# A change to a kernel

A Trainium2 kernel in raw Bass. Each change is traced through the code before it is run; then its result is given, and at the end why.

## The inputs

From the reference program:

~~~python
D_MODEL = 1024
BATCH = 1
SEQ = 256
DEPTH = 2
CTX_LEN = 256
GRID_W = 64
N_HEADS = 8
HEAD_DIM = 64
ATT_W = N_HEADS * HEAD_DIM
WIN_ROWS = 8
WIN_COLS = 16
HY_W = 512
HY_ORDER = 2
HY_SHORT = 3
HY_EMB = 33
HY_BANDS = (HY_EMB - 1) // 2
HY_FILT = 64
HY_DECAY_TARGET = 1e-2
HY_FAST_PCT = 0.3
HY_SLOW_PCT = 1.5
HY_MAX_DECAY = math.log(HY_DECAY_TARGET) / HY_FAST_PCT
HY_MIN_DECAY = math.log(HY_DECAY_TARGET) / HY_SLOW_PCT
HY_DECAY_SHIFT = 0.05
PROJ_W = 3 * ATT_W + 3 * HY_W + 2 * D_MODEL
D_FF = 2816
N_EXPERTS = 8
TOP_K = 2
N_DENSE = (DEPTH + 1) // 2
N_MOE = DEPTH // 2
N_MOD = 6
EPS = 1e-6
kernel_name = "hybrid_na_hyena_moe_dit_block"
_drawn_inputs = setup_inputs
def setup_inputs(seed: int = 0) -> dict:
    key = jax.random.key(seed)
    ks = jax.random.split(key, 32)
    f32 = jnp.float32
    def nrm(k, shape, s):
        return s * jax.random.normal(k, shape, f32)
    D = D_MODEL
    return {
        'x': nrm(ks[0], (BATCH, SEQ, D), 1.0),
        'c': nrm(ks[1], (BATCH, D), 1.0),
        'ctx': nrm(ks[2], (BATCH, CTX_LEN, D), 1.0),
        'c_ctx': nrm(ks[3], (D,), 1.0),
        'w_mod': nrm(ks[4], (DEPTH, D, N_MOD * D), 0.5 * D ** -0.5),
        'b_mod': nrm(ks[5], (DEPTH, N_MOD * D), 0.02),
        'norm1_g': 1.0 + nrm(ks[6], (DEPTH, D), 0.02),
        'norm2_g': 1.0 + nrm(ks[7], (DEPTH, D), 0.02),
        'w_in': nrm(ks[8], (DEPTH, D, PROJ_W), D ** -0.5),
        'rpb': nrm(ks[9], (DEPTH, N_HEADS, 2 * WIN_ROWS - 1, 2 * WIN_COLS - 1), 0.1),
        'hy_conv_w': nrm(ks[10], (DEPTH, HY_SHORT, 3 * HY_W), HY_SHORT ** -0.5),
        'hy_conv_b': nrm(ks[11], (DEPTH, 3 * HY_W), 0.02),
        'hy_w1': nrm(ks[12], (DEPTH, HY_EMB, HY_FILT), HY_EMB ** -0.5),
        'hy_b1': nrm(ks[13], (DEPTH, HY_FILT), 0.1),
        'hy_w2': nrm(ks[14], (DEPTH, HY_FILT, HY_FILT), HY_FILT ** -0.5),
        'hy_b2': nrm(ks[15], (DEPTH, HY_FILT), 0.1),
        'hy_w3': nrm(ks[16], (DEPTH, HY_FILT, HY_ORDER * HY_W), 0.05 * HY_FILT ** -0.5),
        'hy_freq': 1.0 + nrm(ks[17], (DEPTH, 2, HY_FILT), 0.02),
        'hy_bias': nrm(ks[18], (DEPTH, HY_ORDER, HY_W), 0.5),
        'w_pa': nrm(ks[19], (DEPTH, ATT_W, D), ATT_W ** -0.5),
        'w_pb': nrm(ks[20], (DEPTH, HY_W, D), HY_W ** -0.5),
        'w_o': nrm(ks[21], (DEPTH, D, D), D ** -0.5),
        'ffn_w1': nrm(ks[22], (N_DENSE, D, D_FF), D ** -0.5),
        'ffn_w3': nrm(ks[23], (N_DENSE, D, D_FF), D ** -0.5),
        'ffn_w2': nrm(ks[24], (N_DENSE, D_FF, D), D_FF ** -0.5),
        'moe_router': nrm(ks[25], (N_MOE, D, N_EXPERTS), D ** -0.5),
        'moe_w1': nrm(ks[26], (N_MOE, N_EXPERTS, D, D_FF), D ** -0.5),
        'moe_w3': nrm(ks[27], (N_MOE, N_EXPERTS, D, D_FF), D ** -0.5),
        'moe_w2': nrm(ks[28], (N_MOE, N_EXPERTS, D_FF, D), D_FF ** -0.5),
        'final_g': 1.0 + nrm(ks[29], (D,), 0.02),
    }
def setup_inputs(seed=0):
    import zlib
    import numpy as np
    out = dict(_drawn_inputs(seed))
    spreads = {}
    factors = {'norm1_g': 6.966,
     'norm2_g': 15.917,
     'rpb': 48.185,
     'hy_conv_b': 8.0,
     'hy_b1': 3.435,
     'hy_b2': 2.899,
     'hy_freq': 8.0,
     'final_g': 8.87}
    for name, (base, spread) in spreads.items():
        noise = np.random.default_rng([zlib.crc32(name.encode()), seed]).standard_normal(out[name].shape)
        drawn = base * np.exp(spread * noise) if base else spread * noise
        out[name] = __import__('jax').numpy.asarray(drawn.astype(out[name].dtype))
    for name, factor in factors.items():
        out[name] = (out[name] * factor).astype(out[name].dtype)
    return out
~~~

## The kernel

This version passes the check below. Parts that the changes do not touch are left out, as marked.

~~~python
import math
from contextlib import ExitStack
import numpy as np
import concourse.bass as bass
from concourse import mybir
F32 = mybir.dt.float32
R32 = mybir.dt.float32r
U32 = mybir.dt.uint32
ALU = mybir.AluOpType
ACT = mybir.ActivationFunctionType
AX = mybir.AxisListType.X
P = 128
D = 1024
DK = D // P
L = 256
# ... lines 16 to 24 left out
NE = 8
BLK = 256
NB = FF // BLK
NFFT = 384
BINS = 128
HALF = 64
# ... lines 31 to 44 left out
MRING = 4
# ... lines 46 to 57 left out
CAP, GRP = 96, 32
PASSES = 3
ROUNDS = 3
FF_W = (256, 256, 192)
# ... lines 62 to 66 left out
LONG_FROM = len(SHORT)
# ... lines 68 to 72 left out
for e_ in range(8):
    SEQ += [(e_, "up1", 0), (e_, "up3", 0)] + [(e_ - 1, "down", 2)] * (e_ > 0)
    SEQ += [(e_, "up1", 1), (e_, "up3", 1), (e_, "down", 0), (e_, "up1", 2), (e_, "up3", 2), (e_, "down", 1)]
SEQ.append((7, "down", 2))
def units_of(kind, r):
    return 3 if kind == "down" and r == 2 else 4
def rows_before(e):
    return sum(CAP - GRP * (p in SHORT) for p in range(e))
FIRST = {s_: sum(units_of(*q_[1:]) for q_ in SEQ[:i_]) for i_, s_ in enumerate(SEQ)}
N_EXPERT_UNITS = sum(units_of(*q_[1:]) for q_ in SEQ)
def unit_bases():
    base, n = [{}, {}], 0
    for l in range(2):
        stages = [("u", U_U), ("qkv", QKV_U), ("merge", MERGE_U), ("wo", WO_U)]
        if l == 0:
            stages += [("up", UP_U), ("down", DOWN_U)]
# ... lines 89 to 92 left out
def build(nc, t, out):
    base, n_units = unit_bases()
    top = ExitStack()
    with top:
        def sem(name):
            return top.enter_context(nc.semaphore(name))
        def sb(stack, name, shape, dt=F32):
            return stack.enter_context(nc.sbuf_tensor(name, shape, dt))
        with ExitStack() as instead_of_x:
            first_row = sb(instead_of_x, "token_rows_a", [P, 2, D])
            second_row = sb(instead_of_x, "token_rows_b", [P, 2, D])
        with ExitStack() as instead_of_rows:
# ... lines 105 to 110 stand in the diff
            a = SMALL_AT[name]
            ap = small[:, a:a + dict(SMALL)[name]]
            return ap.rearrange(spec, **sizes) if spec else ap
        cvec = part_of("cc", "p (k s) -> p k s", s=2)
        ident = part_of("ident")
        bmod = part_of("b_mod")
# ... lines 117 to 132 left out
        mrow = rs[:, 0:BLK]
# ... lines 134 to 136 left out
        PS = top.enter_context(nc.psum_tensor("psum", [P, 8, 512], F32))
# ... lines 138 to 159 left out
        UV = place("hyena_v", 27, [P, 4, TOK])
# ... lines 161 to 195 left out
        S = place("scores", 75, [P, 2, TOK])
# ... lines 197 to 239 left out
        selT = at("scatter", 30, [P, 1, L], R32)
        XT = at("x_tokens", 133.5, [P, 2, D])
        YO = at("expert_out", 104, [P, D])
        gate_rows = at("gate2_rows", 141.5, [P, D])
        final_rows = at("final_rows", 145.5, [P, D])
# ... lines 245 to 252 left out
        row_root = at("row_roots", 161.9375, [P, 2])
# ... lines 254 to 262 left out
        sil = at("expert_silu", 149.5, [P, ROUNDS, BLK])
        G = at("gathered", 152.5, [P, DK, 3, CAP])
        sel = at("select", 24, [P, 2, NE, CAP], R32)
# ... lines 266 to 294 left out
        a_on, a_ot, a_hi, a_lo = (sem("a_" + s) for s in ("on", "ot", "hi", "lo"))
        a_bias = sem("a_bias")
        a_rb = sem("a_rb")
        g_sig, g_part = sem("gate_b_sig"), sem("gate_b_part")
        half_done, half_hi, half_lo = (sem("half_" + s) for s in ("done", "hi", "lo"))
# ... lines 300 to 306 stand in the diff
        flag_ready = sem("flag_ready")
        order_ready = sem("order_ready")
        r_cnt = sem("r_cnt")
        p_sel = sem("p_sel")
        e_in = [sem(f"e_in{n}") for n in range(RING)]
        e_use, e_silu, e_mid, e_t = (sem("e_" + s) for s in ("use", "silu", "mid", "turned"))
        z_d, e_y = sem("z_down"), sem("e_out")
        y_gated, y_high, y_low, sc_pe, sc_ev = (sem("scatter_" + s) for s in ("gated", "hi", "lo", "pe", "ev"))
        x_pe, x_act, x_dve, gate_ready = (sem("x_" + s) for s in ("turned", "act", "dve", "gate_diag"))
        p_tr, p_selT = sem("p_tr"), sem("p_selT")
        rows_sent, row_ready, final_in = (sem("row_" + s) for s in ("sent", "index", "final"))
        row_in = [[sem(f"row_in{c_}{j_}") for j_ in range(2)] for c_ in range(2)]
        t_sq, t_sum, t_bias, t_root = (sem("t_" + s) for s in ("sq", "sum", "bias", "root"))
# ... lines 320 to 331 left out
        for l in range(2):
            n += 2 * (l == 0)
            for name, count in (("u", U_U), ("qkv", QKV_U), ("merge", 0), ("wo", WO_U)) + \
                    ((("up", 0), ("down", DK)) if l == 0 else ()):
# ... lines 336 to 352 left out
        def done_at(g, e, kind, r):
            return unit_at(g, e, kind, r) + units_of(kind, r)
        def rounds(g, e):
            return 2 if g == 0 and e in SHORT else ROUNDS
        def slots(g, e):
            return GRP * rounds(g, e)
        def scattered_by_pe(g, e):
            return g > 0 or e == NE - 1
        def scatters_before(g, e):
            return 1 + NE * (g - 1) + e if g else 0
        def sel_turned(g, e):
            return selTs[:, e, :] if g else selT[:, 0, :]
        ALL_SCATTERS = 1 + NE * (PASSES - 1)
# ... lines 366 to 386 left out
        def down_part(g, e, rr, q):
            rows = slice(GRP * q, GRP * (q + 1))
# ... lines 389 to 396 left out
        def _(sp):
# ... lines 398 to 409 left out
            for l in range(2):
                b = base[l]
                if l == 0:
# ... lines 413 to 423 left out
                    for u in range(2, U_U):
                        for n in range(MRING if u < LATE_TRIP else 0):
                            sp.wait_ge(md_pe, MRING * (u - 1) + n + 1)
                            if u == 2 and n == MRING - 1:
                                sp.wait_ge(f_dv, 4)
# ... lines 429 to 431 left out
                else:
                    with sp.Fori(0, U_U // 2) as i:
                        for s in range(2):
                            free(b["u"] + 2 * i + s)
                            sp.wait_ge(n_pe, 8 * 2 + pooled[2])
# ... lines 437 to 447 left out
                for n in range(WO_U):
                    if n == 2 and l == 0:
                        sp.wait_ge(unit_done, b["wo"])
                        sp.wait_ge(m_sum, 4)
# ... lines 452 to 455 left out
                if l == 0:
                    with sp.Fori(0, NB) as i:
# ... lines 458 to 460 left out
                    def down_loads(i):
                        for s in range(2):
                            free(b["down"] + 2 * i + s)
                            load(0, s, raw[:, s, 0:11 * P], unit(t["ffn_w2"], 2 * i + s))
                    with sp.Fori(0, DK) as i:
                        down_loads(i)
            sp.wait_ge(unit_done, base[1]["wo"])
            sp.wait_ge(m_lo, 8)
            for n in range(MRING):
                sp.dma_start(mslot(1, MTRIPS - 1, n), t["w_mod"][1][MOD_U - MRING + n]).then_inc(m2_in[n], 16)
            def expert_unit(w, e, u):
                return w[bass.ds(e, 1), u].rearrange("o p c -> (o p) c") if e is not None else w[0, u]
            def experts(g):
                at_place_of = {0: None}
                for e, kind, r in SEQ:
                    if e not in at_place_of:
                        if e == 1 and g == 0:
                            sp.wait_ge(order_ready, 1)
                        at_place_of[e] = sp.value_load(order_i[0:1, e:e + 1], min_val=0, max_val=NE - 1)
                    who = at_place_of[e]
                    for u in range(units_of(kind, r)):
                        n = unit_at(g, e, kind, r) + u
                        if n >= RING:
                            sp.wait_ge(e_use, n - RING + 1)
                        elif n == LATE_MOD_SLOT:
                            sp.wait_ge(md_pe, MOD_U + MRING)
                        elif n == EARLY_SLOTS:
                            sp.wait_ge(lo_done, n_units)
                            sp.wait_ge(unit_done, n_units)
                        if kind == "down":
                            into, src = ering[n % RING][:], expert_unit(t["moe_w2"], who, 4 * r + u)
                        elif r < 2:
                            into, src = ering[n % RING][:], expert_unit(t["moe_" + kind], who, 4 * r + u)
                        else:
                            into, src = ering[n % RING][:, 0:8 * FF_W[2]], expert_unit(t["moe_" + kind + "_rest"], who, u)
                        sp.dma_start(into, src).then_inc(e_in[n % RING], 16)
            experts(0)
            sp.wait_ge(flag_ready, 1)
# ... lines 499 to 508 stand in the diff
            def load(dst, src, s):
                pool.dma_start(dst, src).then_inc(s, 16)
            load(small[:], t["small"], consts_in)
            def dft_loads():
                load(dftf[:], t["dftf"], dft_in)
# ... lines 514 to 528 left out
            for l in range(2):
                if l == 1:
                    load(srows[:], t["cond_rows"], rows_in)
                    load(dftks[1][:], t["dftk"], tap_in[1])
                    pool.wait_ge(unit_done, base[0]["down"])
# ... lines 534 to 555 left out
            pool.wait_ge(rows_sent, 16 * (NE - 1))
# ... lines 557 to 561 left out
        def _(act):
            A = nc.scalar.activation
            def hi(u, s, half, n=2048):
# ... lines 565 to 567 left out
                A(WH[:, s, 0:n], raw[:, s, 0:n], ACT.Copy).then_inc(hi_done, 1)
            def gate_hi(u, i, j):
# ... lines 570 to 575 left out
                A(to, of, ACT.Copy).then_inc(hi_done if j else half_hi, 1)
# ... lines 577 to 579 left out
            def norm_square(q, k):
# ... lines 581 to 586 left out
                A(sq[:, slot, c0:TOK], X[:, k, c0:TOK], ACT.Square).then_inc(n_sq, 1)
# ... lines 588 to 616 left out
            for l in range(2):
# ... lines 618 to 744 left out
                for i in range(4):
# ... lines 746 to 755 left out
                    A(sg[:, :, c0:TOK], PS[:, bank:bank + 2, c0:TOK] if i else att_gates(l), ACT.Tanh, scale=0.5).then_inc(m_sig, 1)
                    merge_hi(8 + 2 * i + 3)
                    act.wait_ge(m_sum, 4 * l + i + 1)
                    A(MH[:, 2 * i:2 * i + 2, c0:TOK], sg[:, :, c0:TOK], ACT.Identity, scale=0.5).then_inc(m_hi, 1)
# ... lines 760 to 768 left out
                if l == 0:
# ... lines 770 to 772 left out
                    A(srows[:], srows[:], ACT.Silu).then_inc(rows_ready, 1)
                    with act.Fori(0, NB) as i:
# ... lines 775 to 777 left out
                        A(sq[:, :, :], PS[:, 0:2, :], ACT.Silu).then_inc(up_silu, 1)
                        ahead_loop(b["up"], i, 2, 1)
                        act.wait_ge(up_mid, i + 2)
                        A(MDH[:, bass.ds(2 * i, 2), :], sq[:, :, :], ACT.Copy).then_inc(up_hi, 1)
                    act.wait_ge(up_lo, NB + 1)
                    root_table()
                    for m in range(DK):
                        for n in range(2):
                            u = b["down"] + 2 * m + n + 2
                            hi(u, n, u // 2, 11 * P if m < DK - 1 else 2048)
                        act.wait_ge(evac, evb[0]["down"] + m + 1)
# ... lines 789 to 792 left out
            def tokens_hi(hf):
                for c in range(2):
                    act.wait_ge(h_tr, 2 * hf + c + 1)
                    A(HTH[:, c, hf * 512:(hf + 1) * 512], PS[:, HTB[2 * hf + c], :], ACT.Copy).then_inc(h_ev, 1)
# ... lines 797 to 799 left out
            A(gt[:, :, 1:2], gt[:, :, 0:1], ACT.Exp).then_inc(r_ev, 1)
            def experts(g):
                def gathered(i):
                    for j in range(0, GATHER_STEPS[i], 2):
                        act.wait_ge(g_pe, gather_steps_before(g, i) + j + 1)
                        A(*gather_out(i, j), ACT.Copy).then_inc(g_act, 1)
                def silu(e, r):
                    n = ROUNDS * (NE * g + e) + r
                    act.wait_ge(e_use, done_at(g, e, "up1", r))
                    if n:
                        act.wait_ge(e_mid, n)
                    A(sil[:, 0:rounds(g, e), 0:FF_W[r]], up_out(0, FF_W[r])[:, 0:rounds(g, e)], ACT.Silu).then_inc(e_silu, 1)
                def rows_out(e):
                    act.wait_ge(e_y, e + 1)
                    n, at_row = slots(0, e), rows_before(e)
                    act.dma_start(expert_rows[at_row:at_row + n, :], YO[0:n, :]).then_inc(rows_sent, 16)
                def high(e):
# ... lines 817 to 823 stand in the diff
                    for c in range(2):
                        act.wait_ge(x_pe, 2 * c + 1)
                        A(XT[:, c, 0:4 * P], PS[:, 6, :], ACT.Copy).then_inc(x_act, 1)
                    act.wait_ge(x_pe, 5)
                    A(gate_rows[:, 0:4 * P], PS[:, 6, :], ACT.Copy).then_inc(x_act, 1)
                def select_turned():
                    for q in range(4 if g else 1):
                        act.wait_ge(p_tr, 4 * g - 3 + q + 1 if g else 1)
                        if g:
                            A(selTs[0:CAP, 2 * q:2 * q + 2, :], PS[0:CAP, 6 + q % 2, :].rearrange("p (e t) -> p e t", e=2), ACT.Copy).then_inc(p_selT, 1)
                        else:
                            A(selT[0:CAP, 0, :], PS[0:CAP, 7, 0:L], ACT.Copy).then_inc(p_selT, 1)
                gathered(0)
                for e in range(NE):
# ... lines 838 to 842 left out
                    elif g:
                        high(e - 1)
                    else:
                        rows_out(e - 1)
                    silu(e, 1)
                    silu(e, 2)
# ... lines 849 to 855 stand in the diff
                    A(sq[:, c, :], XT[:, c, h * 512:(h + 1) * 512], ACT.Square, accum_out=row_sum[:, h, c:c + 1]).then_inc(t_sq, 1)
            experts(0)
            squares(0, 1)
            act.wait_ge(flag_ready, 1)
            with act.If(act.value_load(overi[0:1, 0:1], min_val=0, max_val=1) == 1):
# ... lines 861 to 863 left out
                squares(0, ALL_SCATTERS)
                act.wait_ge(sc_ev, 4 * ALL_SCATTERS)
                act.wait_ge(t_sq, 4)
                act.wait_ge(t_bias, 2)
            act.wait_ge(t_sq, 2)
            for c in range(2):
                act.wait_ge(sc_ev, 3 + c)
                A(sq[:, c, :], XT[:, c, 512:D], ACT.Square, accum_out=row_sum[:, 1, c:c + 1]).then_inc(t_sum, 1)
                if c == 0:
# ... lines 873 to 878 stand in the diff
            TT, TS, STT = V_.tensor_tensor, V_.tensor_scalar, V_.scalar_tensor_tensor
            chain = Chain(dve, dve_chain)
            link = chain.link
            def sine_argument(j):
                dve.wait_ge(f_ac, 2 * j + 1)
# ... lines 884 to 887 left out
                for c in TWO_PI_PARTS:
                    link(STT(a, turns[:], -c, a, ALU.mult, ALU.add))
                TS(a, a, PI_CLIP, -PI_CLIP, ALU.min, ALU.max).then_inc(f_po, 1)
            def acts_folded():
# ... lines 892 to 895 left out
                V_.tensor_copy(act1[:, L:L + 1], act2[:, 0:1]).then_inc(f_po, 1)
# ... lines 897 to 899 left out
            def gate_lo(u, i, j):
# ... lines 901 to 904 left out
                low, of, high = (w.rearrange("p (k j f) -> p k j f", j=2, f=P)[:, :, j, :]
                                 for w in (WL[:, 0, :], raw[:, 0, :], WH[:, 0, :].bitcast(F32)))
                TT(low, of, high, ALU.subtract).then_inc(lo_done if j else half_lo, 1)
            def mod_row(l, i):
                dve.wait_ge(md_pe, MRING * trip(l, i) + MRING)
                V_.tensor_copy(mod_rows(l, i), mod_rows_out(l, i)).then_inc(md_row, 1)
# ... lines 911 to 917 left out
            def mod_row_steps(first, end):
                for v, h, s in MROW_STEPS[first:end]:
# ... lines 920 to 926 left out
                    ins = STT(to, w, 1.0, srows[:, s, :], ALU.mult, ALU.mult, accum_out=mod[:, col, s:s + 1])
                    if h and s:
                        ins.then_inc(md_use, 1)
# ... lines 930 to 977 left out
            for l in range(2):
# ... lines 979 to 1020 left out
                def folded(n):
                    at = (n - 4 * l) % ns * L + l * L
                    up, down = (UV[:, :, at + a:at + a + P] for a in (P, 0))
# ... lines 1024 to 1271 left out
            def expert_order():
                link(TT(below[:], at_place[:], iot[:, 0:NE].unsqueeze(1).to_broadcast(square), ALU.mult))
                link(V_.tensor_reduce(order_f[:], below[:], AX, ALU.add))
                V_.tensor_copy(order_i[:], order_f[:]).then_inc(order_ready, 1)
# ... lines 1276 to 1284 left out
            def row_indices():
# ... lines 1286 to 1293 left out
                V_.tensor_copy(row_i[:], row_f[:].rearrange("p c j -> p (c j)")).then_inc(row_ready, 1)
# ... lines 1295 to 1301 left out
            def row_bias_of(n):
                dve.wait_ge(t_sq, n)
                TS(row_bias[:], row_sum[:, 0, :], 1.0 / D, EPS, ALU.mult, ALU.add).then_inc(t_bias, 1)
            def overflow():
# ... lines 1306 to 1309 left out
                TS(overi[:, 0:1], over[:, 0:1], CAP + 0.5, None, ALU.is_gt).then_inc(flag_ready, 1)
                dve.wait_ge(flag_ready, 1)
            def experts(g):
                def gathered(i):
                    for j in range(1, GATHER_STEPS[i], 2):
                        dve.wait_ge(g_pe, gather_steps_before(g, i) + j + 1)
                        V_.tensor_copy(*gather_out(i, j)).then_inc(g_dve, 1)
                def product(e, r):
                    n = ROUNDS * (NE * g + e) + r
                    dve.wait_ge(e_silu, n + 1)
                    dve.wait_ge(e_use, done_at(g, e, "up3", r))
                    if n:
                        dve.wait_ge(e_t, n)
                    w, R = FF_W[r], rounds(g, e)
                    TT(mid[:, 0:R, 0:w], sil[:, 0:R, 0:w], up_out(2, w)[:, 0:R], ALU.mult).then_inc(e_mid, 1)
                def turned(e, r):
                    n, w, R = ROUNDS * (NE * g + e) + r, FF_W[r], rounds(g, e)
                    dve.wait_ge(e_mid, n + 1)
                    if r:
                        dve.wait_ge(e_use, done_at(g, e, "down", r - 1))
                    elif e:
                        dve.wait_ge(e_use, done_at(g, e - 1, "down", 2))
                    V_.transpose(midT[:, 0:w // GRP, 0:GRP * R].rearrange("p b (r j) -> p r b j", r=R),
                                 mid[:, 0:R, 0:w].rearrange("p r (b j) -> p r b j", j=GRP)).then_inc(e_t, 1)
                def fourth(r):
                    return TT(YO[GRP * r:GRP * (r + 1), 3 * BLK:D], part_out(4, r, BLK)[CAP:P, :], gate_rows[CAP:P, 3 * BLK:D], ALU.mult)
                def short_half(rr, c):
                    a, rows = (2 * rr + c) * BLK, slice(2 * GRP * c, 2 * GRP * (c + 1))
                    return TT(YO[0:2 * GRP, a:a + BLK], PS[rows, 4 + rr, 0:BLK], gate_rows[rows, a:a + BLK], ALU.mult)
                def gated(e):
                    dve.wait_ge(e_use, done_at(g, e, "down", 2))
# ... lines 1341 to 1343 left out
                    else:
                        dve.wait_ge(rows_sent, 16 * e)
                    if rounds(g, e) == 2:
                        for rr in range(2):
                            for c in range(2):
                                last = short_half(rr, c)
                        last.then_inc(e_y, 1)
                        return
                    TT(YO[0:CAP, 0:3 * BLK].rearrange("p (r f) -> p r f", r=3), up_out(4, BLK)[0:CAP],
                       gate_rows[0:CAP, 0:3 * BLK].rearrange("p (r f) -> p r f", r=3), ALU.mult)
# ... lines 1354 to 1398 stand in the diff
                    for c in range(2):
                        dve.wait_ge(sc_pe, 4 * s + 2 * h + c + 1)
                        if s:
                            dve.wait_ge(sc_ev, 4 * s)
                        STT(XT[:, c, h * 512:(h + 1) * 512], PS[:, 2 * h + c, :], wex[:, c, e:e + 1], XT[:, c, h * 512:(h + 1) * 512],
                            ALU.mult, ALU.add).then_inc(sc_ev, 1)
                def rows_added():
                    for j, rows in enumerate((first_row, second_row)):
                        for c in range(2):
                            dve.wait_ge(row_in[c][j], 16)
                            link(STT(XT[:, c, :], rows[:, c, :], row_w[:, c, j:j + 1], XT[:, c, :], ALU.mult, ALU.add))
                def tokens_turned():
                    for c in range(2):
                        dve.wait_ge(x_pe, 2 * c + 2)
                        V_.tensor_copy(XT[:, c, 4 * P:D], PS[:, 7, :]).then_inc(x_dve, 1)
                    dve.wait_ge(x_pe, 6)
                    V_.tensor_copy(gate_rows[:, 4 * P:D], PS[:, 7, :]).then_inc(x_dve, 1)
                if g:
                    dve.wait_ge(e_use, N_EXPERT_UNITS * g)
                    dve.wait_ge(p_tr, 4 * g - 3)
                for i in range(NE // 2):
                    pair = [P, 2, 2, CAP]
                    TT(sel[:, :, 2 * i:2 * i + 2, :], iot[:, g * CAP:(g + 1) * CAP].unsqueeze(1).unsqueeze(1).to_broadcast(pair),
# ... lines 1422 to 1431 left out
                for e in range(NE):
# ... lines 1433 to 1438 left out
                    elif g:
                        parted(e - 1)
# ... lines 1441 to 1445 left out
                    if g == 0 and e == 0:
                        row_indices()
                    if g == 0 and e == NE - 1:
                        rows_added()
                    product(e, 2)
# ... lines 1451 to 1469 stand in the diff
            def mm3(o, wh, wl, xh, xl, first, last):
                MM(o, wh, xh, start=first, stop=False)
                MM(o, wh, xl, start=False, stop=False)
                return MM(o, wl, xh, start=False, stop=last)
            def ready(u):
                pe.wait_ge(lo_done, u + 1)
            def cols(s, k, j):
                a = k * BLK + j * P
# ... lines 1478 to 1485 left out
            def norm_sums(q, ks=range(DK)):
                c0 = norm_c0[q]
                for k in ks:
                    if k < pooled[q] - 1:
                        continue
                    if k == pooled[q] - 1:
                        pe.wait_ge(n_add, adds_before[q] + pooled[q] - 1)
                        MM(PS[:, 7, c0:TOK], ones[:], square_sum(q), start=True, stop=False).then_inc(n_pe, pooled[q])
                        continue
                    pe.wait_ge(n_sq, 8 * q + k + 1)
                    MM(PS[:, 7, c0:TOK], ones[:], sq[:, k % 2, c0:TOK], start=k == 0, stop=k == DK - 1).then_inc(n_pe, 1)
            def mod_units(l, i):
                if l or i:
                    pe.wait_ge(md_row, trip(l, i))
                rows = P // MRING
                for u in range(MRING):
                    if l:
                        pe.wait_ge(m2_in[u], 16)
                    elif i:
# ... lines 1505 to 1507 left out
                    for k in range(2 * u, 2 * u + 2):
                        for n in range(MRING):
                            a = k % 2 * D + n * BLK
                            last = MM(mod_rows_out(l, i)[n * rows:(n + 1) * rows], svec[:, k, :],
# ... lines 1512 to 1604 left out
            for l in range(2):
# ... lines 1606 to 1626 left out
                for o in range(2):
                    for s in range(l, 2):
# ... lines 1629 to 1643 left out
                        for c in range(2):
                            rows = slice(c * HALF, (c + 1) * HALF)
# ... lines 1646 to 1653 left out
                        for ch in range(4):
                            of = slice(ch * P, (ch + 1) * P)
                            for g in range(2):
                                rows = slice(g * HALF, (g + 1) * HALF)
# ... lines 1658 to 1869 left out
            MM(PS[:, 4, 0:NE], ones[:], msk[:, 1, :], start=False, stop=True).then_inc(r_cnt, 1)
            MM(PS[:, 5, 0:2 * NE], tri[:], msk[:].rearrange("p c e -> p (c e)"), start=True, stop=True)
            MM(PS[:, 5, NE:2 * NE], ones[:], msk[:, 0, :], start=False, stop=True, skip_group_check=True).then_inc(r_rank, 1)
            pe.wait_ge(h_ev, 2)
            pe.wait_ge(h_lo, 2)
            def experts(g):
                def gather(i):
                    first, n = GATHERS[i][0], len(GATHERS[i])
                    kp, before = DK // GATHER_STEPS[i], gather_steps_before(g, i)
                    for j in range(GATHER_STEPS[i]):
# ... lines 1880 to 1884 left out
                        elif before:
                            pe.wait_ge((g_act, g_dve)[j], before // 2)
                            if i == 1:
                                pe.wait_ge(p_selT, 4 * g + 1)
                            if g == 0 and i == 1:
                                pe.wait_ge((x_act, x_dve)[j], 3)
                        for kk in range(kp):
                            k = kp * j + kk
                            for h, src in enumerate((HTH, HTL)):
                                for c in range(2):
                                    ins = MM(PS[:, 6 + j % 2, kk * n * CAP:(kk + 1) * n * CAP], src[:, c, k * P:(k + 1) * P],
                                             sel[:, c, first:first + n, :], start=h + c == 0, stop=h + c == 2)
                        ins.then_inc(g_pe, 1)
                def arrived(n):
                    pe.wait_ge(e_in[n % RING], 16 * (n // RING + 1))
                def up(e, kind, r):
# ... lines 1901 to 1908 left out
                    for u in range(4):
                        arrived(n + u)
                        W = ering[(n + u) % RING][:, 0:8 * w].rearrange("p (k c f) -> p k c f", k=2, c=4)
                        for kk in range(2):
                            k = 2 * u + kk
                            for rr in range(rounds(g, e)):
                                o = part_out(bank, rr, w)
                                for q in range(4):
                                    ins = MM(o[GRP * q:GRP * (q + 1), :], G[:, k, at, GRP * rr:GRP * (rr + 1)], W[:, kk, q, :],
                                             start=k == 0 and rr % 2 == 0, stop=k == DK - 1, skip_group_check=True)
                        ins.then_inc(e_use, 1)
                def down(e, r):
                    n, E = unit_at(g, e, "down", r), NE * g + e
                    if r == 0 and 0 < E < NE:
                        pe.wait_ge(e_y, E)
                    elif r == 0 and E:
                        pe.wait_ge(y_gated, 3 * scatters_before(g, e))
                    for u in range(units_of("down", r)):
# ... lines 1927 to 1929 left out
                        W = ering[(n + u) % RING][:].rearrange("p (k c f) -> p k c f", k=2, c=4)
                        for kk in range(2):
                            k = 2 * u + kk
                            for rr in range(rounds(g, e)):
                                for q in range(4):
                                    o, s, c, first = down_part(g, e, rr, q)
                                    ins = MM(o, midT[:, k, GRP * s:GRP * (s + 1)], W[:, kk, c, :],
                                             start=r + k == 0 and first, stop=r == 2 and k == 5, skip_group_check=True)
                        ins.then_inc(e_use, 1)
# ... lines 1939 to 1946 stand in the diff
                                    pe.wait_ge(e_t, ROUNDS * (E + 1))
                            W = ering[(n + u) % RING][:].rearrange("p (k c f) -> p k c f", k=2, c=4)
                            for kk in range(2):
                                k = 2 * u + kk
                                for q in range(4):
# ... lines 1952 to 1963 stand in the diff
                    for h in range(2):
                        if e == NE - 1 and h == 0:
                            pe.wait_ge(e_silu, ROUNDS * (NE * g + e + 1))
# ... lines 1967 to 1973 stand in the diff
                                if i:
                                    ins.then_inc(sc_pe, 1)
                def tokens_turn():
                    for q in range(4):
                        pe.wait_ge((g_act, g_dve)[q % 2], gather_steps_before(g, 1) // 2)
                        if q >= 2:
                            pe.wait_ge((x_act, x_dve)[q % 2], q // 2)
                        for kk in range(4):
                            c = L + q // 2 * P
                            ins = TR(PS[:, 6 + q % 2, kk * P:(kk + 1) * P], X[:, q % 2 * 4 + kk, c:c + P], ident)
                        ins.then_inc(x_pe, 1)
                    pe.wait_ge(gate_ready, 1)
                    for h in range(2):
                        pe.wait_ge((x_act, x_dve)[h], 2)
                        MM(PS[:, 6 + h, :], ones[:], gate_diag[:, 4 * h:4 * h + 4, :].rearrange("p k f -> p (k f)"), start=True, stop=True).then_inc(x_pe, 1)
                def select_turn():
                    for q in range(4 if g else 1):
                        if g == 0:
                            pe.wait_ge(p_sel, NE // 2)
                            pe.wait_ge(x_dve, 3)
                            for c in range(2):
                                ins = TR(PS[0:CAP, 7, c * P:(c + 1) * P], sel[:, c, NE - 1, :].bitcast(F32), ident)
                        else:
# ... lines 1997 to 1999 left out
                            else:
                                pe.wait_ge(p_selT, 4 * g - 3 + q - 1)
                            for j in range(2):
                                for c in range(2):
                                    ins = TR(PS[0:CAP, 6 + q % 2, j * L + c * P:j * L + (c + 1) * P], sel[:, c, 2 * q + j, :].bitcast(F32), ident)
                        ins.then_inc(p_tr, 1)
# ... lines 2006 to 2009 left out
                for e in range(NE):
                    up(e, "up1", 0)
                    up(e, "up3", 0)
                    if e:
                        down(e - 1, 2)
                        if g:
                            scatter(e - 1)
                            pe.wait_ge(sc_ev, 4 * scatters_before(g, e))
# ... lines 2018 to 2033 left out
            with pe.If(pe.value_load(overi[0:1, 0:1], min_val=0, max_val=1) == 1):
                pe.wait_ge(sc_ev, 4)
                experts(1)
                pe.wait_ge(sc_ev, 4 * scatters_before(2, 0))
                experts(2)
class Chain:
    def __init__(self, eng, sem):
        self.eng, self.sem, self.n, self.i, self.per = eng, sem, 0, None, 0
# ... lines 2042 to 2046 left out
    def link(self, ins):
        ins.then_inc(self.sem, 1)
        self.n += 1
        self.eng.wait_ge(self.sem, self.n if self.i is None else self.n + self.per * self.i)
def place_order():
    rising = iter(range(LONG_FROM, NE - 1))
    short = iter(range(LONG_FROM))
    return [NE - 1] + [next(short) if e in SHORT else next(rising) for e in range(1, NE)]
def tables():
# ... lines 2056 to 2069 left out
    low, high = slice(0, BINS), slice(BINS, nbins)
# ... lines 2071 to 2089 left out
def kernel(**inputs):
# ... lines 2091 to 2111 left out
    def expert_down(w):
        w = w.reshape(NE, FF, D)
        rounds = [w[:, 4 * BLK * r:4 * BLK * r + 4 * v].reshape(NE, 4, v // GRP, GRP, D).swapaxes(1, 2).reshape(NE, -1, P, D)
                  for r, v in enumerate(FF_W)]
        return np.concatenate(rounds, axis=1).reshape(NE, FK // 2, 2, P, D).transpose(0, 1, 3, 2, 4).reshape(NE, FK // 2, P, 2 * D)
# ... lines 2117 to 2153 left out
~~~

## The check

Each version is built for the chip and then run in the instruction-level simulator with its race detector on. The run must end, and the outputs must be finite and agree with the reference within bounds. A version can fail by a data race, a semaphore race, a deadlock, NaN or inf, wrong values, a read of memory that it has not written, or a refusal by the build. The simulator fills memory that was never written with NaN and refuses most reads of bytes that still belong to an earlier tile.

## Change 1, to the kernel above

~~~diff
--- before.py
+++ after.py
@@ -105,6 +105,7 @@
             selTs = sb(instead_of_rows, "scatter_rest", [P, NE, L], R32)
             YH = sb(instead_of_rows, "expert_out_hi", [P, D], R32)
             YL = sb(instead_of_rows, "expert_out_lo", [P, D], R32)
+        last_rows = second_row[:, 1, :]
         X = sb(top, "x_residual", [P, DK, TOK])
         small = sb(top, "small_inputs", [P, N_SMALL])
         def part_of(name, spec=None, **sizes):
@@ -300,7 +301,7 @@
         m_sig, m_sum, m_hi, m_lo = (sem("m_" + s) for s in ("sig", "sum", "hi", "lo"))
         up_silu, up_mid, up_hi, up_lo = (sem("up_" + s) for s in ("silu", "mid", "hi", "lo"))
         out_done = sem("out_done")
-        o_ready = sem("o_ready")
+        o_ready, o_scaled, root_ready = sem("o_ready"), sem("o_scaled"), sem("root_ready")
         r_pe, r_mask, r_rank, r_ev, h_tr, h_ev, h_lo = (sem("r_" + s) for s in
             ("pe", "mask", "rank", "ev", "htr", "hev", "hlo"))
         r_top = sem("r_top")
@@ -499,10 +500,9 @@
             with sp.If(sp.value_load(overi[0:1, 0:1], min_val=0, max_val=1) == 1):
                 experts(1)
                 experts(2)
-            for c in range(2):
-                for h in range(2):
-                    sp.wait_ge(o_ready, 2 * c + h + 1)
-                    sp.dma_start(out[c * P:(c + 1) * P, h * 512:(h + 1) * 512], XT[:, c, h * 512:(h + 1) * 512]).then_inc(out_done, 16)
+            for h in range(2):
+                sp.wait_ge(o_ready, h + 1)
+                sp.dma_start(out[0:P, h * 512:(h + 1) * 512], XT[:, 0, h * 512:(h + 1) * 512]).then_inc(out_done, 16)
             sp.wait_ge(out_done, 64)
         @block.gpsimd
         def _(pool):
@@ -817,7 +817,7 @@
                     s, n = scatters_before(g, e), slots(g, e)
                     for i, (a, b) in enumerate(PIECES):
                         act.wait_ge(y_gated, 3 * s + i + 1)
-                        if s and i == 0:
+                        if i == 0:
                             act.wait_ge(sc_pe, 4 * s)
                         A(YH[0:n, a:b], YO[0:n, a:b], ACT.Copy).then_inc(y_high, 1)
                 def tokens_turned():
@@ -849,7 +849,8 @@
                     if e + 1 in GATHER_AT:
                         gathered(GATHER_AT[e + 1])
                 root_table()
-                high(NE - 1)
+                if g:
+                    high(NE - 1)
             def squares(h, n):
                 for c in range(2):
                     act.wait_ge(sc_ev, 4 * (n - 1) + 2 * h + c + 1)
@@ -873,6 +874,13 @@
                     act.wait_ge(t_bias, 1)
                 act.wait_ge(t_sum, c + 1)
                 A(row_root[:, c:c + 1], row_sum[:, 1, c:c + 1], ACT.Sqrt, bias=row_bias[:, c:c + 1], scale=1.0 / D).then_inc(t_root, 1)
+            act.wait_ge(root_ready, 1)
+            for h in range(2):
+                A(XT[:, 1, h * 512:(h + 1) * 512], last_rows[:, h * 512:(h + 1) * 512], ACT.Identity,
+                  scale=row_root[:, 1:2]).then_inc(o_scaled, 1)
+            for h in range(2):
+                act.wait_ge(o_scaled, h + 1)
+                act.dma_start(out[P:L, h * 512:(h + 1) * 512], XT[:, 1, h * 512:(h + 1) * 512]).then_inc(out_done, 16)
         @block.vector
         def _(dve):
             V_ = nc.vector
@@ -1354,45 +1362,45 @@
                     for r in range(ROUNDS):
                         last = fourth(r)
                     last.then_inc(e_y, 1)
+                def last_gated():
+                    e = NE - 1
+                    dve.wait_ge(rows_sent, 16 * e)
+                    dve.wait_ge(z_d, 1)
+                    short_half(0, 0)
+                    short_half(0, 1).then_inc(y_gated, 1)
+                    dve.wait_ge(e_use, done_at(g, e, "down", 2))
+                    short_half(1, 0).then_inc(y_gated, 1)
+                    short_half(1, 1).then_inc(y_gated, 1)
+                    added(e, 0)
+                    added(e, 1)
+                    row_bias_of(2)
                 def parted(e):
-                    s, rows, short = scatters_before(g, e), slots(g, e), rounds(g, e) == 2
+                    s, rows = scatters_before(g, e), slots(g, e)
                     def low(i):
                         a, b = PIECES[i]
-                        dve.wait_ge(y_high, 3 * s + i + 1)
-                        if s and i == 0:
+                        dve.wait_ge(y_high, 3 * (s - 1) + i + 1)
+                        if i == 0:
                             dve.wait_ge(sc_pe, 4 * s)
                         TT(YL[0:rows, a:b], YO[0:rows, a:b], YH[0:rows, a:b].bitcast(F32), ALU.subtract).then_inc(y_low, 1)
                     if e == NE - 1:
                         dve.wait_ge(z_d, g + 1)
                     else:
                         dve.wait_ge(e_use, done_at(g, e, "down", 2))
-                    if s:
-                        dve.wait_ge(y_low, 3 * s)
-                    else:
-                        dve.wait_ge(rows_sent, 16 * (NE - 1))
-                    if short:
-                        short_half(0, 0)
-                        short_half(0, 1).then_inc(y_gated, 1)
-                    else:
-                        TT(YO[0:CAP, 0:2 * BLK], PS[0:CAP, 4, :], gate_rows[0:CAP, 0:2 * BLK], ALU.mult).then_inc(y_gated, 1)
-                        fourth(0)
-                        fourth(1)
+                    if s > 1:
+                        dve.wait_ge(y_low, 3 * (s - 1))
+                    TT(YO[0:CAP, 0:2 * BLK], PS[0:CAP, 4, :], gate_rows[0:CAP, 0:2 * BLK], ALU.mult).then_inc(y_gated, 1)
+                    fourth(0)
+                    fourth(1)
                     low(0)
                     if e == NE - 1:
                         added(e, 0)
                         dve.wait_ge(e_use, done_at(g, e, "down", 2))
-                    if short:
-                        short_half(1, 0).then_inc(y_gated, 1)
-                        short_half(1, 1).then_inc(y_gated, 1)
-                    else:
-                        TT(YO[0:CAP, 2 * BLK:3 * BLK], PS[0:CAP, 5, 0:BLK], gate_rows[0:CAP, 2 * BLK:3 * BLK], ALU.mult).then_inc(y_gated, 1)
-                        fourth(2).then_inc(y_gated, 1)
+                    TT(YO[0:CAP, 2 * BLK:3 * BLK], PS[0:CAP, 5, 0:BLK], gate_rows[0:CAP, 2 * BLK:3 * BLK], ALU.mult).then_inc(y_gated, 1)
+                    fourth(2).then_inc(y_gated, 1)
                     low(1)
                     low(2)
                     if e < NE - 1:
                         added(e, 0)
-                    elif g == 0:
-                        row_bias_of(2)
                     added(e, 1)
                 def added(e, h):
                     s = scatters_before(g, e)
@@ -1451,19 +1459,26 @@
                     if e + 1 in GATHER_AT:
                         gathered(GATHER_AT[e + 1])
                 turned(NE - 1, 2)
-                parted(NE - 1)
+                if g:
+                    parted(NE - 1)
+                else:
+                    last_gated()
             experts(0)
             with dve.If(dve.value_load(overi[0:1, 0:1], min_val=0, max_val=1) == 1):
                 experts(1)
                 experts(2)
                 row_bias_of(4)
+                dve.wait_ge(sc_ev, 4 * ALL_SCATTERS)
+            dve.wait_ge(sc_ev, 4)
             dve.wait_ge(final_in, 16)
-            for c in range(2):
-                dve.wait_ge(t_root, c + 1)
-                link(V_.reciprocal(row_root[:, c:c + 1], row_root[:, c:c + 1]))
-                for h in range(2):
-                    part_of_row = XT[:, c, h * 512:(h + 1) * 512]
-                    STT(part_of_row, part_of_row, row_root[:, c:c + 1], final_rows[:, h * 512:(h + 1) * 512], ALU.mult, ALU.mult).then_inc(o_ready, 1)
+            for h in range(2):
+                TT(last_rows[:, h * 512:(h + 1) * 512], XT[:, 1, h * 512:(h + 1) * 512], final_rows[:, h * 512:(h + 1) * 512], ALU.mult)
+            dve.wait_ge(t_root, 2)
+            V_.reciprocal(row_root[:], row_root[:]).then_inc(root_ready, 1)
+            dve.wait_ge(root_ready, 1)
+            for h in range(2):
+                part_of_row = XT[:, 0, h * 512:(h + 1) * 512]
+                STT(part_of_row, part_of_row, row_root[:, 0:1], final_rows[:, h * 512:(h + 1) * 512], ALU.mult, ALU.mult).then_inc(o_ready, 1)
         @block.tensor
         def _(pe):
             MM, TR = nc.tensor.matmul, nc.tensor.transpose
@@ -1939,8 +1954,9 @@
                 def last_down():
                     e, E = NE - 1, NE * g + NE - 1
                     n = unit_at(g, e, "down", 2)
-                    for rr in range(rounds(g, e)):
-                        for u in range(3):
+                    R = rounds(g, e)
+                    for u in range(3):
+                        for rr in range(R):
                             if rr == 0:
                                 arrived(n + u)
                                 if u == 0:
@@ -1952,12 +1968,20 @@
                                     o, s, c, first = down_part(g, e, rr, q)
                                     ins = MM(o, midT[:, k, GRP * s:GRP * (s + 1)], W[:, kk, c, :],
                                              start=False, stop=k == 5, skip_group_check=True)
-                            if rr == rounds(g, e) - 1:
+                            if rr == R - 1:
                                 ins.then_inc(e_use, 1)
-                        if rr == rounds(g, e) - 2:
-                            ins.then_inc(z_d, 1)
+                            elif u == 2 and rr == R - 2:
+                                ins.then_inc(z_d, 1)
                 def scatter(e):
                     s, rows = scatters_before(g, e), slots(g, e)
+                    if g == 0:
+                        pe.wait_ge(p_selT, 1)
+                        for h in range(2):
+                            pe.wait_ge(y_gated, (1, 3)[h])
+                            for c in range(2):
+                                MM(PS[:, 2 * h + c, :], selT[0:rows, 0, c * P:(c + 1) * P].bitcast(F32), YO[0:rows, h * 512:(h + 1) * 512],
+                                   start=True, stop=True).then_inc(sc_pe, 1)
+                        return
                     if e < NE - 1:
                         pe.wait_ge(e_silu, ROUNDS * (NE * g + e + 1) + 1)
                         pe.wait_ge(e_mid, ROUNDS * (NE * g + e + 1) + 1)
@@ -1967,7 +1991,7 @@
                             pe.wait_ge(e_mid, ROUNDS * (NE * g + e + 1))
                             pe.wait_ge(p_selT, 4 * g + 1)
                         for i, Y, ready in ((0, YH, y_high), (1, YL, y_low)):
-                            pe.wait_ge(ready, 3 * s + (1, 3)[h])
+                            pe.wait_ge(ready, 3 * (s - 1) + (1, 3)[h])
                             for c in range(2):
                                 ins = MM(PS[:, 2 * h + c, :], sel_turned(g, e)[0:rows, c * P:(c + 1) * P], Y[0:rows, h * 512:(h + 1) * 512],
                                          start=i == 0, stop=i == 1)
~~~

### Trace

1. The hunks in order.
- `last_rows = second_row[:, 1, :]` is a new view of 4 KiB per partition.
- New semaphores `o_scaled` and `root_ready`.
- SP sends only rows 0:P, as two DMAs waiting for `o_ready` 1 and 2; `out_done` 64 stays.
- ACT `high`: the `sc_pe` wait is unconditional, and `high(NE - 1)` runs only for g > 0.
- ACT tail: scales `last_rows` into `XT[:, 1]` and sends two DMAs.
- DVE: new `last_gated` for pass 0; `parted` shifts `y_high`/`y_low` by 3 and loses its short branch.
- DVE tail: TT into `last_rows`, one reciprocal, two STTs on `XT[:, 0]`.
- PE `last_down`: `u` becomes the outer loop. PE `scatter`: pass 0 gets an fp32 path on `selT` and `YO`, banks 0 to 3.

2. Which bytes is `last_rows`? `first_row` and `second_row` are [P, 2, D] fp32, 8 KiB each, in a closed stack. `selTs` (8 x 256 x 4 = 8 KiB), `YH` (4 KiB) and `YL` (4 KiB) reuse the range, as `X` appears to. So `second_row[:, 1, :]` is at 12 to 16 KiB, over `YL` and the end of `X`. In pass 0 the earlier user is `rows_added`, which waits for `row_in` and reads inside `link(...)`; DVE therefore has a completed read before its TT. In the overflow branch `YL` is read by PE until `sc_pe` is full; `added` waits for each `sc_pe`, and DVE then waits for `sc_ev` 4 * ALL_SCATTERS. The overwrite is ordered both ways.

3. `last_down`, place 7, pass 0. The old `parted` reached place 7 of pass 0 only with `e == NE - 1`, and it had a `short` branch; 7 in SHORT is thus the evident case, although SHORT's definition is left out, so R = 2. Trips: u=0 rr=0 waits for the arrival and `e_t` 24, then rr=1 increments `e_use`; u=1 likewise; u=2 rr=0 increments `z_d`, rr=1 gives the third `e_use`. The `elif` keeps the two increments on different matmuls. Each `W` is used only in its own `u`, so `e_use` still frees the ring slot after its last read.

4. Is anything half-accumulated when `z_d` fires? At u=2, rr=0 all three units of rr=0 have been issued, and matmuls complete in program order by the Trainium skill's TensorE page. `short_half(0, c)` reads `PS[rows, 4 + rr, ...]`, bank 4, while rr=1 writes what `short_half(1, c)` reads, bank 5. For R=3, `z_d` fires after rr=1 of u=2; bank 4 holds rr=0 and 1 as `PS[0:CAP, 4, :]` and `fourth(0)`, `fourth(1)` expect, and bank 5 stays for rr=2. All matmuls have `start=False`, so the interleaving clears no bits. `down_part`'s body is partly left out, but the readers fix its banks.

5. `last_gated` and the pass-0 scatter. `YO[0:64, 0:512]` comes from `short_half(0, 0)` and `(0, 1)`, the second raising `y_gated` to 1. Columns 512:768 and 768:1024 raise it to 2 and 3. PE waits for (1, 3)[h], so h=0 reads 0:512 after 1 and h=1 reads 512:1024 after 3. `rows` = slots = 64 matches the written partitions. `selT[0:CAP]` is written before `p_selT` 1, which PE waits for. Both operands are fp32 through the bitcast, K = 64, 512 output columns, one bank each: legal. `selT` holds selection values that ACT wrote.

6. The removed PE waits were `e_silu` 24 and `e_mid` 24 before banks 0 to 3 are overwritten. Can a `silu` or a `product` still be reading? `y_gated` 1 comes from DVE after `turned(7, 2)`, which waited for `e_mid` 24; `product(7, 2)` had waited for `e_silu` 24. So `y_gated` 1 implies both. During the scatter PE writes banks 2 and 3 while DVE adds from 0 and 1, and `short_half(1, ...)` reads bank 5. No shared bank.

7. PE now reads `YO` itself, so who overwrites it next? Only `parted` for s=1, and its `y_low` wait is dropped by `s > 1`. DVE has already waited for `sc_pe` 1 to 4 in `added(7, 0)` and `added(7, 1)`, so all four matmuls had finished. In `last_gated` the first overwrite follows `rows_sent` 112, the seventh DMA of `YO`. Does `sq`, written by `squares(0, 1)`, share bytes with `YO`? In the passing version `low(1)` and `low(2)` read `YO` after `added(7, 0)` had released those squares, so an overlap would already have raced.

8. Counts for later passes. `high` and `low` no longer run at s=0; s=1 gives `y_high` 3 * 0 + 1 upward, and `scatter` uses 3 * (s - 1) + (1, 3)[h]. `y_gated` keeps 3 per scatter, so `high`'s 3s + i + 1 and `down`'s 3 * scatters_before hold. At s=1 the wait `sc_pe` 4 is already met by the pass-0 scatter. Last, s=16: `y_low` 45 is needed before `YO` is reused, and scatters 1 to 15 gave 45. Counts agree.

9. Does moving `row_bias_of(2)` deadlock? It waits for `t_sq` 2; ACT's `squares(0, 1)` needs only `sc_ev` 1 and 2, from `added(7, 0)`. ACT then waits for `sc_ev` 3 and 4, from `added(7, 1)`, which now precedes the bias. `t_bias` 1 follows. In the overflow branch `t_sq` 4 and `t_bias` 2 pair as before. No cycle.

10. DVE tail. Before the TT, `sc_ev` 4 covers the last STT on `XT`, and `final_in` covers `final_rows`. The two TTs carry no increment; `reciprocal` after them raises `root_ready`. The skill describes the VectorE queue as strict FIFO, and `short_half(0, 0)` relies on the same completion order in front of an increment. `t_root` 2 covers both columns of `row_root` and, through ACT's `t_sum` waits, every square's read of `XT`. The wait for `root_ready` gives STT a settled scalar, which the VectorE page's warning about stale `[P,1]` operands requires.

11. ACT tail. `root_ready` 1 orders `last_rows`, `row_root[:, 1:2]` and DVE's reads of `XT[:, 1]` before ACT writes there. DVE meanwhile writes only `XT[:, 0]`. An `ACTIVATE` accepts a `[P, 1]` scale from SBUF by the ScalarE page, and the kernel already uses `Identity`. The values are x * final * (1 / root), the same product in another order. Each DMA waits for `o_scaled` h + 1 before reading half h.

12. `out_done`: SP adds 32 and ACT adds 32. The wait is for 64, the total of all four DMAs, so no partial set of engine increments can meet it. `o_ready` reaches exactly 2. Together `out[0:P]` and `out[P:L]` are covered once. Two more semaphores are allocated; the total cannot be formed.

13. Weighing: the riskiest new accesses are PE's direct read of `YO` and ACT's read of `last_rows`. The first closes by `pe.wait_ge(y_gated, (1, 3)[h])` and the `sc_pe` waits in `added`, the second by `act.wait_ge(root_ready, 1)`. No fault was found; the remaining risk lies in the left-out definition of SHORT, in unseen waits, and in the race detector's view of the shared `out_done`. The forecast is a pass.

Verdict before the run: it passes the check (chance of passing: 84 in 100).

### Result

The version passed the check. It also gave the right result on a Trainium2 chip.

## Why change 1 passed

A near version failed with a data race:

~~~text
RaceCondition: Single-core race (core 0)
READ(x_tokens) without proper synchronization with prior op WRITE(x_tokens) which is DVE instruction #898, but this READ is only synchronized with DVE instructions through #896.
[cut]
~~~

From that version to this one:

~~~diff
--- before.py
+++ after.py
@@ -1469,4 +1469,6 @@
                 experts(2)
                 row_bias_of(4)
+                dve.wait_ge(sc_ev, 4 * ALL_SCATTERS)
+            dve.wait_ge(sc_ev, 4)
             dve.wait_ge(final_in, 16)
             for h in range(2):
~~~

The weak place is the new DVE tail. Each `TT` reads `XT[:, 1, h * 512:(h + 1) * 512]`, which `added(e, 0)` and `added(e, 1)` write on the same engine. In the old tail `dve.wait_ge(t_root, c + 1)` stood before the reads of `XT[:, c]`. ACT raises `t_root` only after `act.wait_ge(sc_ev, 3 + c)`, so that wait also covered the `XT` writes. The change puts the `TT`s ahead of `dve.wait_ge(t_root, 2)`, so the cover must come from `dve.wait_ge(sc_ev, 4)`, and after the overflow branch from `dve.wait_ge(sc_ev, 4 * ALL_SCATTERS)`.

The near version lacks exactly those two waits, and its message is a `READ(x_tokens)` against a DVE write, #898, synchronized only through #896. The reader is not named. Likely it is the `TT` with h = 1, after the last `STT` of `added(e, 1)`: the h = 0 half is covered, since `row_bias_of(2)` waits for `t_sq` 2, and the squares waited for `sc_ev` 1 and 2. Which of the two waits answers the message was not run separately.

The rule that decides comes from the message: for the race detector, on VectorE a same-engine read after write needs a wait or an explicit drain; the Trainium skill's VectorE page agrees that the automatic DRAIN after each op does not make it safe.

The trace in hindsight. The forecast was right. Step 10 decided it: "Before the TT, `sc_ev` 4 covers the last STT on `XT`" names one of the two lines whose absence failed the near version, though step 13 ranked the `YO` and `last_rows` reads as riskier. Recounted: `rows_sent` 16 * 7 = 112, the last s = 16 with 3 * 15 = 45, `e_mid` 24, `out_done` 32 + 32 = 64. Step 3 inferred R = 2 from the old `short` branch because SHORT is left out. Steps 2 and 4 leaned on the unseen size of `X` and body of `down_part`. The pass settles for the simulator the doubt about the detector and the shared `out_done`, and the chip result was right.

To carry over. When a VectorE read is moved ahead of a wait on another engine's semaphore, check whether that wait also covered the read's earlier VectorE write, and whether a wait on the write's own semaphore now replaces it.
